# A change to a kernel

A Trainium2 kernel in Tile. Each change is traced through the code before it is run; then its result is given, and at the end why.

## The inputs

From the reference program:

~~~python
D_MODEL = 1024
BATCH = 1
SEQ = 512
DEPTH = 2
HEAD_DIM = 64
N_SLOTS = D_MODEL // HEAD_DIM
SB_HEADS = N_SLOTS // 2
SB_WIDTH = SB_HEADS * HEAD_DIM
DIFF_HEADS = N_SLOTS // 4
DIFF_VDIM = 2 * HEAD_DIM
DIFF_WIDTH = DIFF_HEADS * DIFF_VDIM
DIFF_QK_WIDTH = DIFF_HEADS * 2 * HEAD_DIM
EVEN_IN = 3 * SB_WIDTH + 2 * DIFF_QK_WIDTH + DIFF_WIDTH
DIL_HEADS = N_SLOTS
ODD_IN = 3 * DIL_HEADS * HEAD_DIM
DIL_BRANCHES = ((128, 1), (512, 4), (2048, 16))
W_MAX = 2048
Q_BLOCK = 128
NUM_BUCKETS = 32
MAX_DISTANCE = 128
D_FF = 4 * D_MODEL
PLE_DIM = 256
N_EVEN = (DEPTH + 1) // 2
N_ODD = DEPTH // 2
NORM_EPS = 1e-6
SUBLN_EPS = 1e-5
NEG = -1e30
kernel_name = "hybrid_stickbreak_diff_dilated_trunk"
_drawn_inputs = setup_inputs
def setup_inputs(seed: int = 0) -> dict:
    key = jax.random.key(seed)
    ks = jax.random.split(key, 24)
    nrm = jax.random.normal
    f32 = jnp.float32
    D = D_MODEL
    return {
        "x": nrm(ks[0], (BATCH, SEQ, D), f32),
        "p": nrm(ks[1], (DEPTH, BATCH, SEQ, PLE_DIM), f32),
        "t5_table": 0.5 * nrm(ks[2], (NUM_BUCKETS, N_SLOTS), f32),
        "w_in_even": nrm(ks[3], (N_EVEN, D, EVEN_IN), f32) * D ** -0.5,
        "w_out_even": nrm(ks[4], (N_EVEN, SB_WIDTH + DIFF_WIDTH, D), f32) * (SB_WIDTH + DIFF_WIDTH) ** -0.5,
        "lambda_q1": 0.1 * nrm(ks[5], (N_EVEN, HEAD_DIM), f32),
        "lambda_k1": 0.1 * nrm(ks[6], (N_EVEN, HEAD_DIM), f32),
        "lambda_q2": 0.1 * nrm(ks[7], (N_EVEN, HEAD_DIM), f32),
        "lambda_k2": 0.1 * nrm(ks[8], (N_EVEN, HEAD_DIM), f32),
        "subln_g": 1.0 + 0.02 * nrm(ks[9], (N_EVEN, DIFF_VDIM), f32),
        "w_in_odd": nrm(ks[10], (N_ODD, D, ODD_IN), f32) * D ** -0.5,
        "w_out_odd": nrm(ks[11], (N_ODD, DIL_HEADS * HEAD_DIM, D), f32) * (DIL_HEADS * HEAD_DIM) ** -0.5,
        "norm_mix_g": 1.0 + 0.02 * nrm(ks[12], (DEPTH, D), f32),
        "norm_mlp_g": 1.0 + 0.02 * nrm(ks[13], (DEPTH, D), f32),
        "w_mlp_up": nrm(ks[14], (DEPTH, D, D_FF), f32) * D ** -0.5,
        "w_mlp_down": nrm(ks[15], (DEPTH, D_FF, D), f32) * D_FF ** -0.5,
        "norm_ple_g": 1.0 + 0.02 * nrm(ks[16], (DEPTH, D), f32),
        "w_ple_gate": nrm(ks[17], (DEPTH, D, D), f32) * D ** -0.5,
        "w_ple_proj": nrm(ks[18], (DEPTH, PLE_DIM, D), f32) * PLE_DIM ** -0.5,
        "final_norm_g": 1.0 + 0.02 * nrm(ks[19], (D,), f32),
    }
def setup_inputs(seed=0):
    import zlib
    import numpy as np
    out = dict(_drawn_inputs(seed))
    spreads = {}
    factors = {'lambda_q1': 8.0,
     'lambda_k2': 2.956,
     'subln_g': 5.209,
     'norm_mix_g': 2.82,
     'norm_mlp_g': 2.744,
     'norm_ple_g': 8.0,
     'final_norm_g': 2.841}
    for name, (base, spread) in spreads.items():
        noise = np.random.default_rng([zlib.crc32(name.encode()), seed]).standard_normal(out[name].shape)
        drawn = base * np.exp(spread * noise) if base else spread * noise
        out[name] = __import__('jax').numpy.asarray(drawn.astype(out[name].dtype))
    for name, factor in factors.items():
        out[name] = (out[name] * factor).astype(out[name].dtype)
    return out
~~~

## The kernel

This version passes the check below. Parts that the changes do not touch are left out, as marked.

~~~python
import math
from contextlib import ExitStack
from itertools import chain
import numpy as np
import concourse.bass as bass
import concourse.tile as tile
from concourse import mybir
from concourse.masks import make_identity
from concourse._compat import with_exitstack
F32 = mybir.dt.float32
F32R = mybir.dt.float32r
I32 = mybir.dt.int32
AF = mybir.ActivationFunctionType
ALU = mybir.AluOpType
AX = mybir.AxisListType
P = 128
D = 1024
S = 512
KT = D // P
QT = S // P
HD = 64
FF = 4 * D
PLE = 256
DEPTH = 2
NORM_EPS = 1e-6
SUBLN_EPS = 1e-5
LAMBDA_INIT = 0.8 - 0.6 * math.exp(-0.3 * 0)
BIG = 1e30
UL = 640
WARM = 10
PVLAG = 2
GROUPS = ((2, 3, 0, 1), (0, 1, 2, 3))
def _bucket(dist):
    n = np.maximum(dist, 0)
    nf = np.maximum(n, 1).astype(np.float32)
    large = 16 + (np.log(nf / np.float32(16)) / np.float32(math.log(8.0)) * np.float32(16)).astype(np.int32)
    return np.where(n < 16, n, np.minimum(large, 31))
def _consts():
    d = np.arange(UL) - P
    onehot = np.zeros((32, UL), np.float32)
    b = _bucket(d)
    onehot[b, np.arange(UL)] = 1.0
    offs = np.zeros((2, UL), np.float32)
    cnt = (
        ((d >= 0) & (d <= 128)).astype(np.int64)
        + ((d >= 0) & (d <= 512) & (d % 4 == 0))
        + ((d >= 0) & (d <= 2048) & (d % 16 == 0))
    )
    offs[0] = np.where(d >= 0, 0.0, BIG)
    offs[1] = np.where(cnt > 0, -np.log(np.maximum(cnt, 1)), BIG)
    return onehot, offs
@with_exitstack
def trunk(
    ctx: ExitStack,
    tc: tile.TileContext,
    xT, pT, gvec, t5_table, lambdas, w_in, w_outa, w_outb, w_up, w_down, w_gate, w_proj,
    final_norm_g, onehot, offs, out,
):
    nc = tc.nc
    uid = [0]
    def nm(s):
        uid[0] += 1
        return f"{s}_{uid[0]}"
    cpool = ctx.enter_context(tc.tile_pool(name="cpool", bufs=1))
    dpool = ctx.enter_context(tc.tile_pool(name="dpool", bufs=1, space=bass.MemoryType.DRAM))
    wpool = ctx.enter_context(tc.tile_pool(name="wpool", bufs=2))
    apool = ctx.enter_context(tc.tile_pool(name="apool", bufs=8))
    spool = ctx.enter_context(tc.tile_pool(name="spool", bufs=8))
    psum = ctx.enter_context(tc.tile_pool(name="psum", bufs=2, space=bass.MemoryType.PSUM))
    def const(shape, name, dtype=F32):
        return cpool.tile(shape, dtype, tag=name, name=name)
    T_BUFS = {"e": 5, "tmp": 1, "tmp2": 3}
    def t2k(tag, pool=None, dtype=F32):
        return (pool or spool).tile([P, S], dtype, tag=tag, name=nm(tag), bufs=T_BUFS.get(tag, 2))
    def col(name="c"):
        return spool.tile([P, 1], F32, tag="col", name=nm(name), bufs=24)
    PS_BUFS = {"mm": 3, "sc": 2, "tp": 2, "pv": 1}
    def ps(tag):
        return psum.tile([P, S], F32, tag=tag, name=nm(tag), bufs=PS_BUFS[tag])
    wide = ["mm", "mm", "mm", "sc", "sc", "tp", "tp", "pv"]
    wide_i = [0]
    def ps_wide():
        t = ps(wide[wide_i[0] % 8])
        wide_i[0] += 1
        return t
    lo_eng = [nc.gpsimd]
    def wload(src):
        raw = wpool.tile([P, src.shape[-1]], F32, tag="raw", name=nm("raw"), bufs=2)
        nc.sync.dma_start(raw, src)
        return raw
    def wsplit(raw, i, nk, n, pool=None):
        bufs = 3 if pool is None else 4
        hi = (pool or wpool).tile([P, nk, n], F32R, tag="wh", name=nm("wh"), bufs=bufs)
        lo = (pool or wpool).tile([P, nk, n], F32R, tag="wl", name=nm("wl"), bufs=bufs)
        src = raw[:, i * nk * n:(i + 1) * nk * n].rearrange("p (k c) -> p k c", k=nk)
        nc.scalar.activation(hi, src, AF.Copy)
        if lo_eng[0] is nc.gpsimd:
            for x in range(2):
                kx = slice(x * nk // 2, (x + 1) * nk // 2)
                nc.gpsimd.tensor_tensor(lo[:, kx], src[:, kx], hi[:, kx].bitcast(F32), op=ALU.subtract)
        else:
            nc.vector.tensor_tensor(lo, src, hi.bitcast(F32), op=ALU.subtract)
        return hi, lo
    def block(src, nk, n):
        raw = wload(src)
        return [wsplit(raw, i, nk, n) for i in range(src.shape[-1] // (nk * n))]
    def mm3(acc, lh, ll, rh, rl, start, stop):
        nc.tensor.matmul(acc, lh, rh, start=start, stop=False)
        nc.tensor.matmul(acc, lh, rl, start=False, stop=False)
        nc.tensor.matmul(acc, ll, rh, start=False, stop=stop)
    def lin(acc, wh, wl, ahl, k0, nk, start=True, stop=True):
        for k in range(nk):
            ah, al = ahl[k0 + k]
            mm3(acc, wh[:, k], wl[:, k], ah, al, start and k == 0, stop and k == nk - 1)
    def lin_units(accs, ws, ahl, k0, nk, outer):
        pairs = [(i, k) for k in range(nk) for i in range(len(accs))] if outer else \
            [(i, k) for i in range(len(accs)) for k in range(nk)]
        for i, k in pairs:
            ah, al = ahl[k0 + k]
            mm3(accs[i], ws[i][0][:, k], ws[i][1][:, k], ah, al, k == 0, k == nk - 1)
            yield 2.0
    def run(units):
        for _ in units:
            pass
    def interleave(units, total, steps):
        spent, at = 0.0, 0
        for cost in units:
            spent += cost
            while at < len(steps) and at * total < spent * len(steps):
                steps[at]()
                at += 1
        for step in steps[at:]:
            step()
    last_split = []
    def split_tile(src, scale=None, bufs=8):
        hi = apool.tile([P, S], F32R, tag="hi", name=nm("hi"), bufs=bufs)
        lo = apool.tile([P, S], F32R, tag="lo", name=nm("lo"), bufs=bufs)
        if scale is None:
            nc.scalar.activation(hi, src, AF.Copy)
            nc.vector.tensor_tensor(lo, src, hi.bitcast(F32), op=ALU.subtract)
        else:
            last_split[:] = [nc.scalar.activation(hi, src, AF.Copy, scale=scale).ins]
            nc.vector.scalar_tensor_tensor(lo, src, scale, hi.bitcast(F32), op0=ALU.mult, op1=ALU.subtract)
        return hi, lo
# ... lines 145 to 159 left out
    )
    def rsqrt(y, t, mean, eps, eps_t, scale=1.0, tables=None):
        ln = nc.scalar.activation(y, mean, AF.Ln, bias=eps_t, scale=scale)
        if tables is not None:
            order(ln.ins, tables)
        nc.scalar.activation(y, y, AF.Exp, scale=-0.5)
        nc.vector.tensor_tensor(t, y, y, op=ALU.mult)
        nc.vector.scalar_tensor_tensor(t, mean, eps / scale, t, op0=ALU.add, op1=ALU.mult)
        nc.vector.scalar_tensor_tensor(y, t, 3.0 / scale, y, op0=ALU.subtract, op1=ALU.mult)
    def use_tables(after):
        ins = nc.scalar.preload_act_table_set("natural_log_exp_and_others").ins
        for a in after:
            order(ins, a)
        return ins
    def order(later, earlier):
        tc.add_manual_dep(
            later, earlier.name,
            mybir.DependencyInfo(mybir.DependencyClass.NoSync, mybir.DependencyReason.DATA),
            reason="activation tables")
    class Norm:
        def __init__(self, kind, layer):
            self.kind, self.layer, self.hl, self.acc = kind, layer, {}, None
        def done(self, k, stats=True):
            self.hl[k] = split_tile(h[k], gcol(self.kind, self.layer, k))
            if stats:
                self.stats(k)
        def stats(self, k, after=()):
            sq = t2k("e" if self.acc else "rstd")
            act = nc.scalar.activation(sq, h[k], AF.Square)
            for a in after:
                order(act.ins, a)
            if self.acc is None:
                self.acc = sq
            else:
                nc.vector.tensor_tensor(self.acc, self.acc, sq, op=ALU.add)
        def finish(self, tables=None):
            mp = ps("tp")
            hi, lo = t2k("e", dtype=F32R), t2k("e", dtype=F32R)
            nc.scalar.activation(hi, self.acc, AF.Copy)
            nc.vector.tensor_tensor(lo, self.acc, hi.bitcast(F32), op=ALU.subtract)
            nc.tensor.matmul(mp, ones_r, hi, start=True, stop=False)
            nc.tensor.matmul(mp, ones_r, lo, start=False, stop=True)
            rsqrt(self.acc, t2k("e"), mp, NORM_EPS, eps_n, tables=tables)
            return self.acc
        def parts(self):
            return [self.hl[k] for k in range(KT)]
    def newton(y, x, t):
        nc.vector.tensor_tensor(t, y, y, op=ALU.mult)
        nc.vector.scalar_tensor_tensor(t, t, -0.5, x, op0=ALU.mult, op1=ALU.mult)
        nc.vector.scalar_tensor_tensor(y, t, 1.5, y, op0=ALU.add, op1=ALU.mult)
    def rsqrt_cols(dst, x, t):
        nc.vector.tensor_scalar(dst.bitcast(I32), x.bitcast(I32), 1, None, op0=ALU.arith_shift_right)
        nc.vector.tensor_scalar(
            dst.bitcast(I32), dst.bitcast(I32), -1, 0x5F3759DF, op0=ALU.mult, op1=ALU.add)
        for _ in range(3):
            newton(dst, x, t)
    def tok_cols(rstd):
        rp = ps("tp")
        for t in range(QT):
            nc.tensor.transpose(rp[:, t * P:(t + 1) * P], rstd[:, t * P:(t + 1) * P], ident)
        rc = spool.tile([P, QT], F32, tag="rcol", name=nm("rcol"), bufs=2)
        nc.vector.tensor_scalar(rc, rp.rearrange("p (t c) -> p t c", c=P)[:, :, 0], -0.5, None, op0=ALU.mult)
        return rc
# ... lines 223 to 226 left out
    def gcol(kind, layer, k):
        j = 16 * kind + 8 * layer + k
        return gcols[:, j:j + 1]
    nc.scalar.preload_act_table_set("natural_log_exp_and_others")
    warm = ps("mm")
    for _ in range(WARM):
        nc.tensor.matmul(warm[:, 0:P], ident, ident, start=True, stop=True)
    norm = Norm(0, 0)
    raw0 = wpool.tile([P, 2 * KT * P], F32, tag="raw", name=nm("raw"), bufs=2)
    raw0v = raw0.rearrange("p (i k c) -> p i k c", i=2, k=KT)
    src0 = w_in[0, 0].rearrange("p (i k c) -> p i k c", i=2, k=KT)
    blk0 = [tuple(wpool.tile([P, KT, P], F32R, tag=t, name=nm(t), bufs=3) for t in ("wh", "wl")) for _ in range(2)]
# ... lines 239 to 244 left out
    for k in range(KT):
        norm.done(k, stats=False)
        if k in chunks:
            for i, (hi, lo) in enumerate(blk0):
                ck = chunks[k]
                nc.scalar.activation(hi[:, ck], raw0v[:, i, ck], AF.Copy)
                nc.vector.tensor_tensor(lo[:, ck], raw0v[:, i, ck], hi[:, ck].bitcast(F32), op=ALU.subtract)
    urow = dpool.tile([2, 16, UL], F32, tag="urow", name="urow")
    def prepare():
        a, b, c, d = (t2k("e") for _ in range(4))
        lamt = t2k("tmp")[:, 0:4 * HD].rearrange("p (j c) -> p j c", j=4)
        nc.sync.dma_start(d[0:32, 384:400], t5_table)
        nc.sync.dma_start(a[0:32], onehot[:, 0:512])
        nc.sync.dma_start(d[0:32, 0:128], onehot[:, 512:640])
        for l, m in enumerate((b, c)):
            nc.sync.dma_start(m[0:16], bass.AP(tensor=offs.tensor, offset=offs.offset + l * UL, ap=[[0, 16], [1, 512]]))
        nc.sync.dma_start(
            d[0:16, 128:384].rearrange("p (l c) -> p l c", l=2),
            bass.AP(tensor=offs.tensor, offset=offs.offset + 512, ap=[[0, 16], [UL, 2], [1, 128]]))
        nc.sync.dma_start(lamt, bass.AP(tensor=lambdas.tensor, offset=lambdas.offset, ap=[[0, P], [HD, 4], [1, HD]]))
        for c0, src, offm in ((0, a[0:32], (b[0:16], c[0:16])),
                              (512, d[0:32, 0:128], (d[0:16, 128:256], d[0:16, 256:384]))):
            up = ps("sc")[0:16, 0:src.shape[-1]]
            nc.tensor.matmul(up, d[0:32, 384:400], src, start=True, stop=True)
            for l in range(2):
                nc.vector.scalar_tensor_tensor(offm[l], up, -1.0, offm[l], op0=ALU.mult, op1=ALU.add)
                nc.sync.dma_start(urow[l, :, c0:c0 + src.shape[-1]], offm[l])
        nc.vector.tensor_tensor(lamt[:, 0:2, :], lamt[:, 0:2, :], lamt[:, 2:4, :], op=ALU.mult)
        lsum = const([P, 2], "lsum")
        nc.vector.reduce_sum(lsum, lamt[:, 0:2, :], axis=AX.X)
        nc.scalar.activation(lsum, lsum, AF.Exp)
        nc.vector.tensor_tensor(neglam, lsum[:, 1:2], lsum[:, 0:1], op=ALU.subtract)
        nc.vector.tensor_scalar(neglam, neglam, -LAMBDA_INIT, None, op0=ALU.add)
        nc.vector.tensor_scalar(gsub, gcols[:, 48:49], -0.5 * (D // P) * (1.0 - LAMBDA_INIT), None, op0=ALU.mult)
    pjd = dpool.tile([DEPTH, KT, P, S], F32, tag="pjd", name="pjd")
    def ple_units(layer):
        raw = wpool.tile([P, 2 * KT * P], F32, tag="raw", name=nm("raw"), bufs=2)
        nc.sync.dma_start(raw[:, 0:2 * S].rearrange("p (k c) -> p k c", k=2), pT[layer].rearrange("k p c -> p k c"))
        ph, pl = wsplit(raw, 0, 2, S)
        raw = wload(w_proj[layer])
        for c in range(2):
            wh, wl = wsplit(raw, c, 2, 512)
            for i in range(4):
                acc = ps("mm")
                sl = slice(i * P, (i + 1) * P)
                for k in range(2):
                    if layer < DEPTH - 1:
                        mm3(acc, wh[:, k, sl], wl[:, k, sl], ph[:, k], pl[:, k], k == 0, k == 1)
                    else:
                        mm3(acc, ph[:, k, sl], pl[:, k, sl], wh[:, k], wl[:, k], k == 0, k == 1)
                    yield 2.0
                t = t2k("tmp2")
                nc.scalar.activation(t, acc, AF.Copy)
                nc.sync.dma_start(pjd[layer, 4 * c + i], t)
    KLB = 2
    klz = [[const([P, S], f"klz{s}{x}", F32R) for x in range(KLB)] for s in range(2)]
    kl_i = [0]
    for x in range(KLB):
        nc.gpsimd.memset(klz[0][x][64:128].bitcast(F32), 0.0)
        nc.gpsimd.memset(klz[1][x][0:64].bitcast(F32), 0.0)
    def mixer(layer, norm, nxt):
        st = ExitStack()
        mpool = st.enter_context(tc.tile_pool(name=f"mpool{layer}", bufs=2))
        NSLOT = 13
        pth = [mpool.tile([P, NSLOT, P], F32R, tag=f"pth{i}", name=nm("pth"), bufs=1) for i in range(2)]
        ptl = [mpool.tile([P, NSLOT, P], F32R, tag=f"ptl{i}", name=nm("ptl"), bufs=1) for i in range(2)]
        for t in pth + ptl:
            nc.gpsimd.memset(t[:, 11, :].bitcast(F32), 0.0)
        pt_i = [0]
        ahl = norm.parts()
        stat = {}
        def statistics():
            if not layer:
                for k in range(KT):
                    norm.stats(k, last_split)
            stat["rstd"] = norm.finish(use_tables(sig_tail) if layer else None)
            stat["rcol"] = tok_cols(stat["rstd"])
        nblk = [0]
        def next_block():
            nblk[0] += 1
            return w_in[layer, nblk[0] - 1]
        first = []
        oT = [mpool.tile([P, S], F32, tag=f"o{k}", name=nm("o"), bufs=1) for k in range(KT)]
        def project(g, cur):
            kind = "dil" if layer else ("sb" if g < 2 else "diff")
            start = not first
            first.append(g)
            v = mpool.tile([P, QT, 512], F32R, tag="v", name=nm("v"), bufs=2)
            def values():
                raw = wload(next_block())
                banks = [ps_wide() if start else ps("mm") for _ in range(QT // 2)]
                accs = [b[:, c:c + 256] for b in banks for c in (0, 256)]
                for half in range(2):
                    wh, wl = wsplit(raw, half, 4, 256)
                    for t in range(QT):
                        for k in range(4):
                            ah, al = ahl[4 * half + k]
                            tk = slice(t * P, (t + 1) * P)
                            mm3(accs[t], ah[:, tk], al[:, tk], wh[:, k], wl[:, k],
                                half == 0 and k == 0 and t % 2 == 0, half == 1 and k == 3 and t % 2 == 1)
                            yield 1.0
                        if half == 1 and t % 2 == 1:
                            evacuate_values(t - 1, accs[t - 1])
                            evacuate_values(t, accs[t])
            def evacuate_values(t, acc):
                sc = stat["rcol"][:, t:t + 1]
                if kind == "diff":
                    src = acc
                    vh, vl = v[:, t, 0:256], v[:, t, 256:512]
                else:
                    src = acc.rearrange("p (a c) -> p a c", a=4)
                    vv = v[:, t, :].rearrange("p (a b c) -> p a b c", a=4, b=2)
                    vh, vl = vv[:, :, 0, :], vv[:, :, 1, :]
                nc.scalar.activation(vh, src, AF.Copy, scale=sc)
                nc.vector.scalar_tensor_tensor(vl, src, sc, vh.bitcast(F32), op0=ALU.mult, op1=ALU.subtract)
            heads = []
            def queries_keys():
                qscale = -0.5 * HD ** -0.5 if kind == "sb" else 0.5 * HD ** -0.5
                qk, waiting = [], []
                for isq in (True, False):
# ... lines 365 to 369 left out
                    if start and isq:
                        yield from lin_units(accs, blk, ahl, 0, KT, True)
                        waiting = accs
                        continue
                    for i, acc in enumerate(accs):
                        yield from lin_units([acc], [blk[i]], ahl, 0, KT, False)
                        if waiting:
                            statistics()
                            for x, held in enumerate(waiting):
                                evacuate(True, x, held, qk, qscale)
                            waiting = []
                        evacuate(isq, i, acc, qk, qscale)
            def evacuate(isq, i, acc, qk, qscale):
# ... lines 383 to 386 left out
                if isq:
                    qq = []
                    for a, b in ((lower, upper), (upper, lower)):
                        q = mpool.tile([P, S], F32R, tag="qq", name=nm("qq"), bufs=6)
# ... lines 391 to 394 left out
                else:
                    for s, (a, b) in enumerate(((lower, upper), (upper, lower))):
                        kl = klz[s][kl_i[0] % KLB]
                        kh = mpool.tile([P, S], F32R, tag="kh", name=nm("kh"), bufs=5)
# ... lines 399 to 411 left out
        def scores(hd, i):
            q, kh, kl = hd
            n = max(256, P * (i + 1))
            sp = ps("sc")
            qs = slice(i * P, (i + 1) * P)
            nc.tensor.matmul(sp[:, 0:n], q[:, qs], kh[:, 0:n], start=True, stop=False)
            nc.tensor.matmul(sp[:, 0:n], q[:, qs], kl[:, 0:n], start=False, stop=True)
            return sp
        def load_bias(slot):
            bt = mpool.tile([P, S], F32, tag="bias", name=nm("bias"), bufs=3)
            src = bass.AP(tensor=urow.tensor, offset=urow.offset + (layer * 16 + slot) * UL + 1, ap=[[1, P], [1, S]])
            nc.sync.dma_start(bt, src)
            return bt
        def soft(hd, bt, i):
            n = P * (i + 1)
            sp = scores(hd, i)
            e = t2k("e")
            mn, s, r = col("mn"), col("s"), col("r")
            nc.vector.tensor_tensor_reduce(
                e[:, 0:n], sp[:, 0:n], bt[:, 0:n][:, ::-1], op0=ALU.add, op1=ALU.min,
                scale=1.0, scalar=3e38, accum_out=mn)
            nc.scalar.activation(e[:, 0:n], e[:, 0:n], AF.Exp, scale=-1.0, bias=mn, accum_out=s)
            nc.vector.reciprocal(r, s)
            return e, r
        def transpose_in(e, i, pt):
            n = P * (i + 1)
            tp = ps("tp")
            for j in range(i + 1):
                nc.tensor.transpose(tp[:, j * P:(j + 1) * P], e[:, j * P:(j + 1) * P], ident)
            src = tp[:, 0:n].rearrange("p (j c) -> p j c", c=P)
            dh = pth[pt][:, i:i + 3 * i + 1:3, :]
            dl = ptl[pt][:, i:i + 3 * i + 1:3, :]
            nc.scalar.activation(dh, src, AF.Copy)
            nc.vector.tensor_tensor(dl, src, dh.bitcast(F32), op=ALU.subtract)
        def pv(parts):
            op = ps("pv")
            nmm = len(parts) * QT
            c = 0
            for j in range(QT):
                s0, q0 = (11, 256) if j == 3 else (4 * j, P * j)
                for stat, pt in parts:
                    mov = pt[:, s0:3 * j + 4, :].rearrange("p a b -> p (a b)")
                    nc.tensor.matmul(op[:, q0:S], stat(j), mov, start=c == 0, stop=c == nmm - 1)
                    c += 1
            return op
        def attend(g, kind, v, heads):
            LAG = 3
# ... lines 459 to 508 left out
            def subnorm(x):
                o = oT[2 * g + x]
                hi, rs, lo = t2k("tmp2", dtype=F32R), t2k("tmp2"), t2k("tmp2", dtype=F32R)
                nc.scalar.activation(rs, o, AF.Square)
                nc.scalar.activation(hi, rs, AF.Copy)
                nc.vector.tensor_tensor(lo, rs, hi.bitcast(F32), op=ALU.subtract)
                mp = ps("pv")
                nc.tensor.matmul(mp, ones_r, hi, start=True, stop=False)
                nc.tensor.matmul(mp, ones_r, lo, start=False, stop=True)
                rsqrt(rs, t2k("tmp2"), mp, SUBLN_EPS, eps_s, scale=float(D // P))
                nc.vector.scalar_tensor_tensor(o, o, gsub, rs, op0=ALU.mult, op1=ALU.mult)
            def step(n):
                m = n - LAG
                if 0 <= m < QT * nh:
                    transpose_in(ready.pop(m), m % QT, pts[m // QT])
                if n < QT * nh:
                    ready[n] = weights(n // QT, n % QT)
                m = n - LAG - PVLAG
                if m >= 0 and m % QT == QT - 1 and m // QT < nh:
                    combine(m // QT)
                m -= 1
                if kind == "diff" and m >= 0 and m % QT == QT - 1 and m // QT < nh:
                    subnorm(m // QT)
            return [(lambda n=n: step(n)) for n in range(QT * nh + LAG + PVLAG + (kind == "diff"))]
# ... lines 533 to 535 left out
        def spread(units, every):
            for x, cost in enumerate(units):
                if x % every == 0 and len(ohl) < 6:
                    ohl.append(split_tile(oT[tiles[len(ohl)]]))
                yield cost
        def out_first():
            ohl.extend(split_tile(oT[k]) for k in tiles[len(ohl):6])
            for c in range(4):
                for i, ws in enumerate(block(w_outa[layer, c], 6, P)):
                    acc = ps("mm")
                    yield from lin_units([acc], [ws], ohl, 0, 6, False)
                    nc.vector.tensor_tensor(h[2 * c + i], h[2 * c + i], acc, op=ALU.add)
        cur = []
        run(project(groups[0], cur))
        if layer == 0:
            prepare()
        for n, g in enumerate(groups[1:]):
            steps = attend(*cur)
            cur = []
            if layer == 0 and n == 2:
                interleave(chain(ple_units(0), project(g, cur)), 132.0, steps)
            else:
                interleave(project(g, cur), 100.0, steps)
        if layer == 0:
            interleave(chain(spread(ple_units(1), 2), out_first()), 100.0, attend(*cur))
        else:
            interleave(out_first(), 72.0, attend(*cur))
        ohl += [split_tile(oT[k]) for k in tiles[6:8]]
        for c, (wh, wl) in enumerate(block(w_outb[layer], 2, 512)):
            for i in range(4):
                acc = ps_wide()
                cs = slice(i * P, (i + 1) * P)
                lin(acc, wh[:, :, cs], wl[:, :, cs], ohl, 6, 2)
                nc.vector.tensor_tensor(h[4 * c + i], h[4 * c + i], acc, op=ALU.add)
                nxt.done(4 * c + i)
        st.close()
    def mlp(layer, fpool, norm, nxt):
        ahl = norm.parts()
        rstd = None
        NCH = 4
        for ch in range(NCH):
            uhl = []
            for c in range(4):
                blk = block(w_up[layer, 4 * ch + c], KT, P)
                accs = [ps_wide() for _ in range(2)]
                run(lin_units(accs, blk, ahl, 0, KT, ch == 0 and c == 0))
                if rstd is None:
                    rstd = norm.finish(use_tables(sig_tail) if layer == 0 else None)
                for acc in accs:
                    u = t2k("u", fpool)
                    nc.vector.scalar_tensor_tensor(u, acc, 0.0, rstd, op0=ALU.max, op1=ALU.mult)
                    nc.scalar.activation(u, u, AF.Square, scale=0.5)
                    uh = fpool.tile([P, S], F32R, tag="uh", name=nm("uh"), bufs=12)
                    ul = fpool.tile([P, S], F32R, tag="ul", name=nm("ul"), bufs=12)
                    nc.scalar.activation(uh, u, AF.Copy)
                    nc.vector.tensor_tensor(ul, u, uh.bitcast(F32), op=ALU.subtract)
                    uhl.append((uh, ul))
            for c in range(4):
                blk = block(w_down[layer, 4 * ch + c], KT, P)
                for i in range(2):
                    acc = ps_wide()
                    lin(acc, blk[i][0], blk[i][1], uhl, 0, KT)
                    nc.vector.tensor_tensor(h[2 * c + i], h[2 * c + i], acc, op=ALU.add)
                    if ch == NCH - 1:
                        nxt.done(2 * c + i)
    def ple_proj(layer, pool):
        pj = []
        for i in range(KT):
            t = pool.tile([P, S], F32, tag=f"pj{i}", name=nm("pj"), bufs=1)
            nc.sync.dma_start(t, pjd[layer, i])
            pj.append(t)
        return pj
    def ple_t(layer, fpool, pj, norm, nxt):
        ahl = norm.parts()
        for c in range(4):
            blk = block(w_gate[layer, c], KT, P)
            accs = [ps_wide() for _ in range(2)]
            run(lin_units(accs, blk, ahl, 0, KT, c == 0))
            if c == 0:
                rstd = norm.finish()
            for i, acc in enumerate(accs):
                k = 2 * c + i
                gt = t2k("gt", fpool)
                nc.vector.tensor_tensor(gt, acc, rstd, op=ALU.mult)
                sg = nc.scalar.activation(gt, gt, AF.Sigmoid, scale=-0.5)
                sig_tail[:] = [sg.ins]
                nc.vector.tensor_tensor(gt, gt, pj[k], op=ALU.mult)
                nc.vector.tensor_tensor(h[k], h[k], gt, op=ALU.add)
                nxt.done(k)
    def ple_final(layer, fpool, pj, norm):
        gb = fpool.tile([P, D], F32, tag="gb", name=nm("gb"), bufs=1)
        nc.sync.dma_start(gb, bass.AP(tensor=final_norm_g.tensor, offset=final_norm_g.offset, ap=[[0, P], [1, D]]))
        ahl = norm.parts()
        hk = []
        for t in range(QT):
            ht = fpool.tile([P, D], F32, tag=f"ht{t}", name=nm("ht"), bufs=1)
            for c in range(2):
# ... lines 633 to 635 left out
                nc.vector.tensor_copy(ht[:, 512 * c:512 * c + 512], tp)
            hk.append(ht)
        ssq = [fpool.tile([P, 3], F32, tag=f"ssq{t}", name=nm("ssq"), bufs=1) for t in range(QT)]
        done = []
        def finish(t, r, after=()):
            cp = nc.scalar.activation(hk[t][:, 0:512], hk[t][:, 0:512], AF.Copy, scale=r)
            nc.sync.dma_start(out[0, t * P:(t + 1) * P, 0:512], hk[t][:, 0:512])
            sc = nc.vector.scalar_tensor_tensor(
                hk[t][:, 512:1024], hk[t][:, 512:1024], r, gb[:, 512:1024], op0=ALU.mult, op1=ALU.mult)
            if after:
                order(cp.ins, after[0].ins)
                order(sc.ins, after[1].ins)
            nc.sync.dma_start(out[0, t * P:(t + 1) * P, 512:1024], hk[t][:, 512:1024])
        for c in range(2):
# ... lines 650 to 656 left out
            def contract(t, b, i):
                tk = slice(t * P, (t + 1) * P)
                c0, n = parts[t][i]
                wh, wl = gw[b]
                for k in range(2):
                    ah, al = ahl[2 * b + k]
                    mm3(accs[t][i][:, 0:n], ah[:, tk], al[:, tk], wh[:, k, c0:c0 + n], wl[:, k, c0:c0 + n],
                        b == 0 and k == 0, b == 3 and k == 1)
            if c == 0:
                for b in range(4):
                    for t in range(QT):
                        contract(t, b, 0)
                    if b == 1:
                        rcol = tok_cols(norm.finish())
            for t in range(QT):
                last = c == 1 and t == QT - 1
                for i, (c0, n) in enumerate(parts[t]):
                    if c == 1:
                        for b in range(4):
                            contract(t, b, i)
                    gt = t2k("gt", fpool)[:, 0:n]
                    hs = hk[t][:, 512 * c + c0:512 * c + c0 + n]
                    sg = nc.scalar.activation(gt, accs[t][i][:, 0:n], AF.Sigmoid, scale=rcol[:, t:t + 1])
                    nc.vector.tensor_tensor(gt, gt, pj[4 * c + t][:, c0:c0 + n], op=ALU.mult)
                    ad = nc.vector.tensor_tensor(hs, hs, gt, op=ALU.add)
                    nc.scalar.activation(gt, hs, AF.Square, accum_out=ssq[t][:, c + i:c + i + 1])
                if c == 0:
                    nc.gpsimd.tensor_tensor(hk[t][:, 0:512], hk[t][:, 0:512], gb[:, 0:512], op=ALU.mult)
                    continue
                m, r, w = (spool.tile([P, 1], F32, tag="fin", name=nm("fin"), bufs=6) for _ in range(3))
                sq = ssq[t]
                nc.vector.tensor_tensor(m, sq[:, 0:1], sq[:, 1:2], op=ALU.add)
                nc.vector.tensor_scalar(m, m, 1.0 / D, NORM_EPS, op0=ALU.mult, op1=ALU.add)
                if last:
                    tables = use_tables([sg.ins])
                    ln = nc.scalar.activation(r, sq[:, 2:3], AF.Ln, scale=1.0 / D, bias=m)
                    order(ln.ins, tables)
                    ex = nc.scalar.activation(r, r, AF.Exp, scale=-0.5)
                    nc.vector.scalar_tensor_tensor(m, sq[:, 2:3], 1.0 / D, m, op0=ALU.mult, op1=ALU.add)
                    newton(r, m, w)
                else:
                    rsqrt_cols(r, m, w)
                done.append((t, r))
                if t < QT - 2:
                    finish(*done.pop())
        for t, r in done[::-1]:
            finish(t, r, () if t == QT - 1 else (ex, ad))
    sig_tail = []
    for layer in range(DEPTH):
        n_mlp, n_ple, n_next = Norm(1, layer), Norm(2, layer), Norm(0, layer + 1)
        mixer(layer, norm, n_mlp)
        with tc.tile_pool(name=f"ppool{layer}", bufs=1) as ppool:
            lo_eng[0] = nc.vector
            pj = ple_proj(layer, ppool)
            with tc.tile_pool(name=f"fpool{layer}", bufs=1) as fpool:
                mlp(layer, fpool, n_mlp, n_ple)
            with tc.tile_pool(name=f"gpool{layer}", bufs=1) as gpool:
                if layer < DEPTH - 1:
                    ple_t(layer, gpool, pj, n_ple, n_next)
                else:
                    ple_final(layer, gpool, pj, n_ple)
        norm = n_next
        lo_eng[0] = nc.gpsimd
def _pack(w, rows, c0, n, subs, split_rows=False):
    t = np.stack([w[r * P:(r + 1) * P, c0:c0 + n] for r in rows], axis=1)
    if split_rows:
        t = t.reshape(P, subs, len(rows) // subs, n)
    else:
        t = t.reshape(P, len(rows), subs, n // subs).transpose(0, 2, 1, 3)
    return t.reshape(P, -1)
def _feeds(a):
    tiles = [[2 * g + d for g in gs for d in range(2)] for gs in GROUPS]
    all8 = range(KT)
    w_in = []
    for layer, w in enumerate((a["w_in_even"][0], a["w_in_odd"][0])):
        blocks = []
        for j, g in enumerate(GROUPS[layer]):
            if layer:
                q, k, v = 256 * g, D + 256 * g, 2 * D + 256 * g
            elif g < 2:
                q, k, v = 256 * g, 512 + 256 * g, 1024 + 256 * g
            else:
                q, k, v = 1536 + 256 * (g - 2), 2048 + 256 * (g - 2), 2560 + 256 * (g - 2)
            qk = [_pack(w, all8, c, 256, 2) for c in (q, k)]
            vv = [_pack(w, all8, v, 256, 2, True)]
            blocks += vv + qk if j else qk + vv
        w_in.append(blocks)
    w_out = (a["w_out_even"][0], a["w_out_odd"][0])
    up, down, gate, proj = (a[n] for n in ("w_mlp_up", "w_mlp_down", "w_ple_gate", "w_ple_proj"))
    layers = range(DEPTH)
    gs = [a[n].reshape(DEPTH * KT, P) for n in ("norm_mix_g", "norm_mlp_g", "norm_ple_g")] + [a["subln_g"]]
    onehot, offs = _consts()
    feeds = {
        "xT": a["x"][0].T.reshape(KT, P, S),
        "pT": a["p"][:, 0].transpose(0, 2, 1).reshape(DEPTH, 2, P, S),
        "gvec": np.concatenate(gs, axis=0).T,
        "t5_table": a["t5_table"],
        "lambdas": np.concatenate([a[n] for n in ("lambda_q1", "lambda_q2", "lambda_k1", "lambda_k2")], axis=0),
        "w_in": np.array(w_in),
        "w_outa": np.array([[_pack(w_out[l], tiles[l][:6], 256 * c, 256, 2) for c in range(4)] for l in layers]),
        "w_outb": np.array([_pack(w_out[l], tiles[l][6:], 0, D, 2) for l in layers]),
        "w_up": np.array([[_pack(up[l], all8, 256 * c, 256, 2) for c in range(16)] for l in layers]),
        "w_down": np.array([[_pack(down[l], range(8 * ch, 8 * ch + 8), 256 * c, 256, 2)
                             for ch in range(4) for c in range(4)] for l in layers]),
        "w_gate": np.array([[_pack(gate[0], all8, 256 * c, 256, 2) for c in range(4)],
                            [_pack(gate[1], range(4 * hf, 4 * hf + 4), 512 * c, 512, 2, True)
                             for c in range(2) for hf in range(2)]]),
        "w_proj": np.array([_pack(proj[l], range(2), 0, D, 2) for l in layers]),
        "final_norm_g": a["final_norm_g"],
        "onehot": onehot,
        "offs": offs,
    }
    return {n: np.ascontiguousarray(v) for n, v in feeds.items()}
_OUTS = [((1, S, D), "float32")]
def kernel(**inputs):
    import concourse.bacc as _bacc
    import concourse.tile as _tile
    from concourse.bass_utils import run_bass_kernel_spmd as _run
    nc = _bacc.Bacc("TRN2", target_bir_lowering=False, num_devices=1)
    arrays, args = {}, []
    for name, a in _feeds({n: np.asarray(v) for n, v in inputs.items()}).items():
        arrays[f"in_{name}_dram"] = a
        args.append(nc.dram_tensor(f"in_{name}_dram", a.shape, mybir.dt.from_np(a.dtype), kind="ExternalInput").ap())
    for i, (shape, dtype) in enumerate(_OUTS):
        dt = mybir.dt.from_np(np.dtype(dtype))
        args.append(nc.dram_tensor(f"out_{i}_dram", shape, dt, kind="ExternalOutput").ap())
    with _tile.TileContext(nc) as tc:
        trunk(tc, *args)
    r = _run(nc, [arrays], core_ids=[0])
    return r.results[0]["out_0_dram"]
~~~

## The check

Each version is built for the chip and then run in the instruction-level simulator with its race detector on. The run must end, and the outputs must be finite and agree with the reference within bounds. A version can fail by a data race, a semaphore race, a deadlock, NaN or inf, wrong values, a read of memory that it has not written, or a refusal by the build. The simulator fills memory that was never written with NaN and refuses most reads of bytes that still belong to an earlier tile. Tile gives a tile its slot at its first write; tiles of one tag take their slots in the order in which the code first writes them, while other ready work may be reordered; a deadlock over slots is found when the kernel is built.

## Change 1, to the kernel above

~~~diff
--- before.py
+++ after.py
@@ -70,8 +70,9 @@
     def const(shape, name, dtype=F32):
         return cpool.tile(shape, dtype, tag=name, name=name)
     T_BUFS = {"e": 5, "tmp": 1, "tmp2": 3}
+    mix = []
     def t2k(tag, pool=None, dtype=F32):
-        return (pool or spool).tile([P, S], dtype, tag=tag, name=nm(tag), bufs=T_BUFS.get(tag, 2))
+        return (pool or (mix[0] if tag in ("tmp", "tmp2") else spool)).tile([P, S], dtype, tag=tag, name=nm(tag), bufs=T_BUFS.get(tag, 2))
     def col(name="c"):
         return spool.tile([P, 1], F32, tag="col", name=nm(name), bufs=24)
     PS_BUFS = {"mm": 3, "sc": 2, "tp": 2, "pv": 1}
@@ -297,14 +298,16 @@
                 nc.scalar.activation(t, acc, AF.Copy)
                 nc.sync.dma_start(pjd[layer, 4 * c + i], t)
     KLB = 2
-    klz = [[const([P, S], f"klz{s}{x}", F32R) for x in range(KLB)] for s in range(2)]
     kl_i = [0]
-    for x in range(KLB):
-        nc.gpsimd.memset(klz[0][x][64:128].bitcast(F32), 0.0)
-        nc.gpsimd.memset(klz[1][x][0:64].bitcast(F32), 0.0)
     def mixer(layer, norm, nxt):
         st = ExitStack()
         mpool = st.enter_context(tc.tile_pool(name=f"mpool{layer}", bufs=2))
+        mix[:] = [mpool]
+        klz = [[mpool.tile([P, S], F32R, tag=f"klz{s}{x}", name=nm("klz"), bufs=1) for x in range(KLB)]
+               for s in range(2)]
+        for x in range(KLB):
+            nc.gpsimd.memset(klz[0][x][64:128].bitcast(F32), 0.0)
+            nc.gpsimd.memset(klz[1][x][0:64].bitcast(F32), 0.0)
         NSLOT = 13
         pth = [mpool.tile([P, NSLOT, P], F32R, tag=f"pth{i}", name=nm("pth"), bufs=1) for i in range(2)]
         ptl = [mpool.tile([P, NSLOT, P], F32R, tag=f"ptl{i}", name=nm("ptl"), bufs=1) for i in range(2)]
@@ -569,35 +572,116 @@
                 nc.vector.tensor_tensor(h[4 * c + i], h[4 * c + i], acc, op=ALU.add)
                 nxt.done(4 * c + i)
         st.close()
+    HW = S // 2
+    T1, B11, T3, B21, B22, T2, T4 = range(7)
     def mlp(layer, fpool, norm, nxt):
         ahl = norm.parts()
-        rstd = None
+        rstd = []
         NCH = 4
-        for ch in range(NCH):
-            uhl = []
+        sides = [[fpool.tile([P, S], F32, tag=f"side{x}{c}", name=nm("side"), bufs=1) for x in range(2)] for c in range(4)]
+        hidden = {}
+        def up(ch, c):
+            blk = block(w_up[layer, 4 * ch + c], KT, P)
+            accs = [ps_wide() for _ in range(2)]
+            run(lin_units(accs, blk, ahl, 0, KT, ch == 0 and c == 0))
+            if not rstd:
+                rstd.append(norm.finish(use_tables(sig_tail) if layer == 0 else None))
+            u = fpool.tile([P, 7, HW], F32, tag="u", name=nm("u"), bufs=1)
+            uh = fpool.tile([P, 7, HW], F32R, tag="uh", name=nm("uh"), bufs=5)
+            ul = fpool.tile([P, 7, HW], F32R, tag="ul", name=nm("ul"), bufs=5)
+            for i, acc in enumerate(accs):
+                ui = u[:, B11 + 2 * i:B11 + 2 * i + 2].rearrange("p a c -> p (a c)")
+                nc.vector.scalar_tensor_tensor(ui, acc, 0.0, rstd[0], op0=ALU.max, op1=ALU.mult)
+                nc.scalar.activation(ui, ui, AF.Square, scale=0.5)
+            parts = slice(0, 7)
+            if ch < NCH - 1:
+                nc.vector.tensor_tensor(
+                    u[:, T1:T3 + 1:2], u[:, B11:B22 + 1:3], u[:, T3:T3 + 1].to_broadcast([P, 2, HW]), op=ALU.subtract)
+                nc.vector.scalar_tensor_tensor(
+                    u[:, T2], u[:, T1], -1.0, u[:, B22], op0=ALU.mult, op1=ALU.subtract)
+                nc.vector.scalar_tensor_tensor(
+                    u[:, T4], u[:, T2], -1.0, u[:, B21], op0=ALU.mult, op1=ALU.subtract)
+            else:
+                parts = slice(B11, B22 + 1)
+            nc.scalar.activation(uh[:, parts], u[:, parts], AF.Copy)
+            nc.vector.tensor_tensor(ul[:, parts], u[:, parts], uh[:, parts].bitcast(F32), op=ALU.subtract)
+            hidden[ch, c] = (uh, ul)
+        def down(ch, c):
+            raw = wload(w_down[layer, 4 * ch + c])
+            rv = raw.rearrange("p (s k c) -> p s (k c)", s=4, k=4)
+            A12, A22, S3, A11 = range(4)
+            sums = fpool.tile([P, 3, S], F32, tag="sums", name=nm("sums"), bufs=1)
+            S1, S2, S4 = range(3)
+            nc.vector.tensor_tensor(sums[:, S1], rv[:, S3], rv[:, A22], op=ALU.add)
+            nc.vector.tensor_tensor(sums[:, S2], sums[:, S1], rv[:, A11], op=ALU.add)
+            nc.vector.tensor_tensor(rv[:, S3], rv[:, S3], rv[:, A11], op=ALU.add)
+            nc.vector.tensor_tensor(sums[:, S4], sums[:, S2], rv[:, A12], op=ALU.add)
+            def split(src):
+                n = src.shape[1]
+                if n == 2:
+                    hi, lo = (wpool.tile([P, 2, 4, P], F32R, tag=t, name=nm(t), bufs=3) for t in ("wh", "wl"))
+                else:
+                    hi, lo = (fpool.tile([P, 1, 4, P], F32R, tag=t, name=nm(t), bufs=2) for t in ("w1h", "w1l"))
+                src = src.rearrange("p s (k c) -> p s k c", k=4)
+                nc.scalar.activation(hi, src, AF.Copy)
+                nc.vector.tensor_tensor(lo, src, hi.bitcast(F32), op=ALU.subtract)
+                return hi, lo
+            us = [hidden[ch, k] for k in range(4)]
+            banks = [ps_wide() for _ in range(4)]
+            def product(bank, half, w, x, t, start, stop):
+                wh, wl = w
+                acc = banks[bank][:, half * HW:half * HW + HW]
+                for k, (uh, ul) in enumerate(us):
+                    mm3(acc, wh[:, x, k], wl[:, x, k], uh[:, t], ul[:, t], start and k == 0, stop and k == 3)
+            def total(x, bank):
+                if ch == 0:
+                    nc.scalar.activation(sides[c][x], banks[bank], AF.Copy)
+                else:
+                    nc.vector.tensor_tensor(sides[c][x], sides[c][x], banks[bank], op=ALU.add)
+            w = split(sums[:, S1:S2 + 1])
+            product(0, 0, w, 0, T1, True, False)
+            product(0, 1, w, 1, T2, False, True)
+            total(0, 0)
+            w = split(rv[:, S3:A11 + 1])
+            product(1, 0, w, 0, T3, True, False)
+            product(1, 1, w, 1, B11, False, True)
+            total(1, 1)
+            product(2, 1, split(sums[:, S4:S4 + 1]), 0, B22, True, False)
+            w = split(rv[:, A12:A22 + 1])
+            product(2, 0, w, 0, B21, False, True)
+            nc.vector.tensor_tensor(h[2 * c], h[2 * c], banks[2], op=ALU.add)
+            product(3, 0, w, 1, T4, True, True)
+            nc.vector.tensor_tensor(h[2 * c + 1][:, 0:HW], h[2 * c + 1][:, 0:HW], banks[3][:, 0:HW], op=ALU.subtract)
+        def side_sums(c):
+            left, right = slice(0, HW), slice(HW, S)
+            (s1t1, s2t2), (s3t3, a11b11) = ((x[:, left], x[:, right]) for x in sides[c])
+            h12, h21, h22 = h[2 * c][:, right], h[2 * c + 1][:, left], h[2 * c + 1][:, right]
+            for dst, x, op in ((s2t2, a11b11, ALU.add), (h12, s2t2, ALU.add), (s3t3, s2t2, ALU.add),
+                               (h21, s3t3, ALU.subtract), (h12, s1t1, ALU.add), (s3t3, s1t1, ALU.add),
+                               (h22, s3t3, ALU.subtract)):
+                nc.vector.tensor_tensor(dst, dst, x, op=op)
+        def down_last(c):
+            blk = block(w_down[layer, 4 * (NCH - 1) + c], KT, P)
+            uhl = [tuple(x[:, B11 + 2 * i:B11 + 2 * i + 2].rearrange("p a c -> p (a c)") for x in hidden[NCH - 1, k])
+                   for k in range(4) for i in range(2)]
+            for i in range(2):
+                acc = ps_wide()
+                lin(acc, blk[i][0], blk[i][1], uhl, 0, KT)
+                nc.vector.tensor_tensor(h[2 * c + i], h[2 * c + i], acc, op=ALU.add)
+                nxt.done(2 * c + i)
+        for c in range(4):
+            up(0, c)
+        for ch in range(1, NCH):
+            up(ch, 0)
             for c in range(4):
-                blk = block(w_up[layer, 4 * ch + c], KT, P)
-                accs = [ps_wide() for _ in range(2)]
-                run(lin_units(accs, blk, ahl, 0, KT, ch == 0 and c == 0))
-                if rstd is None:
-                    rstd = norm.finish(use_tables(sig_tail) if layer == 0 else None)
-                for acc in accs:
-                    u = t2k("u", fpool)
-                    nc.vector.scalar_tensor_tensor(u, acc, 0.0, rstd, op0=ALU.max, op1=ALU.mult)
-                    nc.scalar.activation(u, u, AF.Square, scale=0.5)
-                    uh = fpool.tile([P, S], F32R, tag="uh", name=nm("uh"), bufs=12)
-                    ul = fpool.tile([P, S], F32R, tag="ul", name=nm("ul"), bufs=12)
-                    nc.scalar.activation(uh, u, AF.Copy)
-                    nc.vector.tensor_tensor(ul, u, uh.bitcast(F32), op=ALU.subtract)
-                    uhl.append((uh, ul))
-            for c in range(4):
-                blk = block(w_down[layer, 4 * ch + c], KT, P)
-                for i in range(2):
-                    acc = ps_wide()
-                    lin(acc, blk[i][0], blk[i][1], uhl, 0, KT)
-                    nc.vector.tensor_tensor(h[2 * c + i], h[2 * c + i], acc, op=ALU.add)
-                    if ch == NCH - 1:
-                        nxt.done(2 * c + i)
+                down(ch - 1, c)
+            for c in range(1, 4):
+                up(ch, c)
+                if ch == NCH - 1:
+                    side_sums(c)
+        side_sums(0)
+        for c in range(4):
+            down_last(c)
     def ple_proj(layer, pool):
         pj = []
         for i in range(KT):
@@ -705,16 +789,15 @@
     for layer in range(DEPTH):
         n_mlp, n_ple, n_next = Norm(1, layer), Norm(2, layer), Norm(0, layer + 1)
         mixer(layer, norm, n_mlp)
-        with tc.tile_pool(name=f"ppool{layer}", bufs=1) as ppool:
-            lo_eng[0] = nc.vector
-            pj = ple_proj(layer, ppool)
-            with tc.tile_pool(name=f"fpool{layer}", bufs=1) as fpool:
-                mlp(layer, fpool, n_mlp, n_ple)
-            with tc.tile_pool(name=f"gpool{layer}", bufs=1) as gpool:
-                if layer < DEPTH - 1:
-                    ple_t(layer, gpool, pj, n_ple, n_next)
-                else:
-                    ple_final(layer, gpool, pj, n_ple)
+        lo_eng[0] = nc.vector
+        with tc.tile_pool(name=f"fpool{layer}", bufs=1) as fpool:
+            mlp(layer, fpool, n_mlp, n_ple)
+        with tc.tile_pool(name=f"gpool{layer}", bufs=1) as gpool:
+            pj = ple_proj(layer, gpool)
+            if layer < DEPTH - 1:
+                ple_t(layer, gpool, pj, n_ple, n_next)
+            else:
+                ple_final(layer, gpool, pj, n_ple)
         norm = n_next
         lo_eng[0] = nc.gpsimd
 def _pack(w, rows, c0, n, subs, split_rows=False):
@@ -724,6 +807,9 @@
     else:
         t = t.reshape(P, len(rows), subs, n // subs).transpose(0, 2, 1, 3)
     return t.reshape(P, -1)
+def _pack4(w, r0, c0):
+    t = w[r0 * P:(r0 + 8) * P, c0:c0 + 2 * P].reshape(4, 2, P, 2, P)
+    return np.stack([t[:, j, :, i].transpose(1, 0, 2) for i, j in ((0, 1), (1, 1), (1, 0), (0, 0))], axis=1).reshape(P, -1)
 def _feeds(a):
     tiles = [[2 * g + d for g in gs for d in range(2)] for gs in GROUPS]
     all8 = range(KT)
@@ -756,8 +842,8 @@
         "w_outa": np.array([[_pack(w_out[l], tiles[l][:6], 256 * c, 256, 2) for c in range(4)] for l in layers]),
         "w_outb": np.array([_pack(w_out[l], tiles[l][6:], 0, D, 2) for l in layers]),
         "w_up": np.array([[_pack(up[l], all8, 256 * c, 256, 2) for c in range(16)] for l in layers]),
-        "w_down": np.array([[_pack(down[l], range(8 * ch, 8 * ch + 8), 256 * c, 256, 2)
-                             for ch in range(4) for c in range(4)] for l in layers]),
+        "w_down": np.array([[_pack(down[l], range(8 * ch, 8 * ch + 8), 256 * c, 256, 2) if ch == 3 else
+                             _pack4(down[l], 8 * ch, 256 * c) for ch in range(4) for c in range(4)] for l in layers]),
         "w_gate": np.array([[_pack(gate[0], all8, 256 * c, 256, 2) for c in range(4)],
                             [_pack(gate[1], range(4 * hf, 4 * hf + 4), 512 * c, 512, 2, True)
                              for c in range(2) for hf in range(2)]]),
~~~

### Trace

1. Hunks in order.
- `t2k`: tags `tmp`, `tmp2` move from `spool` to `mix[0]`, the current `mpool`.
- `klz`: four [128,512] tiles and their memsets move from `cpool` into `mpool`, per layer.
- `mlp`: the down projection becomes a seven-product scheme. The `fpool` tags are now `side*` (8), `u` (1), `uh`/`ul` (5 each, [128,7,256]), `sums`, `w1h`/`w1l`. It uses four `ps_wide` banks per `down`, and `wh`/`wl` of shape [128,2,4,128].
- Layer loop: `ppool` is dropped and `pj` is loaded into `gpool`.
- `_pack4` and `w_down`: new layout for ch 0 to 2.

2. Is `mix[0]` set before use? `tmp` is taken in `prepare()`, `tmp2` in `ple_units` and `subnorm`, all called inside `mixer` after `mix[:] = [mpool]`. `attend`, `weights` and `combine` are partly left out, but they nest in `mixer`. Each layer rezeroes its `klz` halves. The writes of the other halves in `evacuate` are left out.

3. Packing. `t` has axes (k, j, p, i, c), where the hidden tile is 2k+j and the output tile is 2c+i. `t[:, j, :, i].transpose(1, 0, 2)` is (p,k,c). Stacking gives s0=(i0,j1), s1=(i1,j1), s2=(i1,j0), s3=(i0,j0), so A12, A22, `S3`=A21, A11 with Aij as output i, hidden j. The view `"p (s k c) -> p s (k c)"` gives c = 2048/16 = 128. `up(ch, c)` makes hidden tiles 8ch+2c+i, so `hidden[ch, k]` pairs with k.

4. Slots of `u`. For i=0 the write is `u[:, 1:3]`: slot 1 = B11, slot 2 = B12 (the slot named T3). For i=1 it is slots 3, 4 = B21, B22. The subtract writes `u[:, 0:3:2]` from `u[:, 1:5:3]` (slots 1, 4) minus broadcast slot 2. So T1 = B11−B12 and T3 = B22−B12.

5. Does slot 2 get overwritten while still needed? Both output rows read slot 2, and row 1 also writes it. Row 0 streams first and writes only slot 0. Row 1 writes element e of slot 2 after reading element e. `tensor_tensor` has no two-port mode in the Trainium skill's "VectorE: DVE Perf Modes", so there is one ascending stream. Each old value is read before it is replaced. Next, T2 = −T1−B22 = B12−B11−B22 and T4 = −T2−B21. All seven slots are written before `uh[:, 0:7]` copies them. For ch 3 only slots 1:5 are copied, and `down_last` reads only 1:5.

6. Algebra. Write a,b,c,d = A11,A12,A21,A22 and w,x,y,z = B11,B12,B21,B22. S1=c+d, S2=a+c+d, S3=a+c (computed after S1 has read A21), S4=a+b+c+d.
- C11 should be aw+by. The left half of bank 2 adds by only. `side_sums` has destinations `s2t2`, `h12`, `s3t3`, `h21`, `h22`, and no `h[2c][:, left]`. `a11b11` is used only in `s2t2 += a11b11`. The term aw never reaches C11.
- C12: S4·z + U + S1T1, with U = S2(x−w−z)+aw and S1T1 = (c+d)(w−x). The w terms give −(a+c+d)+a+(c+d) = 0. The x terms give a. The z terms give b. The result is ax+bz, which is correct.
- C21 = −d·T4 − (S3T3+U), with T4 = w+z−x−y and V = S3T3+U = (a+c)(z−x)+(a+c+d)(x−w−z)+aw = dx − (c+d)w − dz. Then −V = −dx+(c+d)w+dz and −dT4 = −dw−dz+dx+dy. The sum is cw+dy, which is correct.
- C22 = −(V+S1T1) = −dx+(c+d)w+dz−(c+d)w+(c+d)x = cx+dz, which is correct.

7. Could aw enter C11 elsewhere? `product(1, 1, w, 1, B11, ...)` puts it in the right half of bank 1, and `total(1, 1)` moves that to `sides[c][1]`. Bank 2's left half receives only `product(2, 0, w, 0, B21, False, True)`. `down_last` adds only ch 3. So for tokens 0 to 255 and even output tiles, the hidden tiles 0, 2, 4, … 22 are missing from the MLP sum, 12 of 32. With `norm_mlp_g` scaled by 2.744 and the activation squared, this is a large finite error in both layers.

8. PSUM flags. The first product in a bank has `start=True`. By the Trainium skill's "PSUM — Partial Sum Buffer", this clears the written-bits of the whole bank on the quadrants written. The second half, with `start=False`, first overwrites and then accumulates. Each bank has one start, so no group is clobbered, including bank 2, where the right half goes first. Banks 0 to 2 are read whole after both halves are written. Bank 3 is read only at `[:, 0:HW]`, which is the part written.

9. PSUM slots. Four consecutive `wide` entries take at most 3 `mm`, 2 `sc`, 2 `tp` or 1 `pv`, all within `PS_BUFS`. The index stays even: mixer 8 plus its own even counts, `up` 2, `down` 4. Each bank is released by its `total` or add, which does not need a later bank.

10. `uh`/`ul` with bufs=5. `up(0,0..3)` takes 4 slots and `up(1,0)` takes the fifth. The four `down(0,c)` calls read `hidden[0,*]` and come before `up(1,1)`, which then finds slots free. Live after `up(1,3)`: 4, and `up(2,0)` makes 5. At ch 3, `down(2,*)` precedes `up(3,1)`. No wait closes on itself.

11. `wh`/`wl` bufs=3: `down` takes three in order, each released by its products. The shape is 4 KiB, equal to [128,8,128]. `w1h` holds one tile per `down`. `sums` (bufs 1) is released after the S4 split. `raw` is held to the A12/A22 split, with a second slot free. `u` (bufs 1) is released by the `ul` subtract.

12. `sides`: written at ch 0 by a full-bank Copy and added to at ch 1 and 2. `side_sums(1..3)` and `side_sums(0)` come after `down(2,*)`. `nxt.done` follows both. `rstd[0]` lives in tag `rstd` (2 slots), and the next norm takes the other slot.

13. Space per partition in KiB. `fpool`: sides 16, `u` 7, `uh` 35, `ul` 35, `sums` 6, `w1h`/`w1l` 8, total 107. Alongside it: `wpool` 16+12+12 = 40, `apool` 32, `spool` `e` 10 and `rstd` 4 plus columns, and `h` 16 plus small constants whose lines are left out. That is 209 against about 208 usable in the Trainium skill's "SBUF — State Buffer". In bytes: 109568+40960+32768+14336+16384 = 214016. The figure 224−16 KiB is 212992, so the sum is 1024 over before `col` (24 slots), `rcol`, `fin`, `ident` and `ones_r` (512 each). The old MLP phase held 52+16+8+8 = 84 KiB where the new one holds 107. `h` is counted as eight [128,512] fp32 tiles, as its `[:, HW:S]` slices and eight indices require. Its pool is left out, but it is live throughout.

14. Weighing. The missing A11·B11 term gives wrong values on every schedule, but only if the build succeeds. The tiles summed in step 13, `h` included, alone exceed the usable figure by about 1 KiB, and the constants and column tiles add more. A refusal for space comes before any run. The usable figure is approximate, so wrong values rank a close second. The forecast is a build refusal for SBUF space at `fpool`.

Verdict before the run: the build refuses it (chance of passing: 3 in 100).

### Result

The version was refused by the build.

~~~text
ValueError: Not enough space for pool "fpool0" with 107 kb per partition, max_allocated=0 in MemoryType.SB. There was 102.46875 kb per partition left
  Pool allocated at kernel.py:793
  line 870, in kernel: trunk(tc, *args)
~~~

## Trying a fix

Step 13 found it: the message asks 107 kb for `fpool0`, its total exactly, with 102.46875 left, so 4.53125 must go. `w1h`/`w1l` cost 8, though `wh`/`wl` fit that tile. Steps 6 and 7 found the hidden second fault: C11 lacks `a11b11`.

~~~diff
--- before.py
+++ after.py
@@ -618,9 +618,5 @@
             nc.vector.tensor_tensor(sums[:, S4], sums[:, S2], rv[:, A12], op=ALU.add)
             def split(src):
-                n = src.shape[1]
-                if n == 2:
-                    hi, lo = (wpool.tile([P, 2, 4, P], F32R, tag=t, name=nm(t), bufs=3) for t in ("wh", "wl"))
-                else:
-                    hi, lo = (fpool.tile([P, 1, 4, P], F32R, tag=t, name=nm(t), bufs=2) for t in ("w1h", "w1l"))
+                hi, lo = (wpool.tile([P, src.shape[1], 4, P], F32R, tag=t, name=nm(t), bufs=3) for t in ("wh", "wl"))
                 src = src.rearrange("p s (k c) -> p s k c", k=4)
                 nc.scalar.activation(hi, src, AF.Copy)
@@ -659,5 +655,5 @@
             for dst, x, op in ((s2t2, a11b11, ALU.add), (h12, s2t2, ALU.add), (s3t3, s2t2, ALU.add),
                                (h21, s3t3, ALU.subtract), (h12, s1t1, ALU.add), (s3t3, s1t1, ALU.add),
-                               (h22, s3t3, ALU.subtract)):
+                               (h22, s3t3, ALU.subtract), (h[2 * c][:, left], a11b11, ALU.add)):
                 nc.vector.tensor_tensor(dst, dst, x, op=op)
         def down_last(c):
~~~

`fpool` falls to 99 KiB, 3.46875 below the space left. Each `down` now takes four `wh`/`wl` pairs from three slots; the fourth waits only for the bank 0 products, which come earlier, so no cycle forms. `gpool` has the 16 KiB of `pj` but also the 16 KiB moved out of the outer pools. The added term completes C11. Left-out uses of `tmp2` and rounding in the seven-product sums remain as risks. Chance of passing: 86 in 100.

The patched version passed the check.

The run confirms that the patched version builds, ends and agrees with the reference; it was not run on a chip. Both hunks were run together, so neither is proven alone. The patch cures the space fault and completes the seven-product scheme. It gives up the separate double buffer of `w1h` and `w1l`: the last `wh`/`wl` pair of each `down` must now wait for the bank 0 products. The check found no other fault.

## Why change 1 failed

A pool must fit in the SBUF left by the pools already open. That rule comes from the message, which sets the sum over all the tags of `fpool0` against the space that was left. Before the change, `u`, `uh` and `ul` took 4 + 24 + 24 = 52 KiB, and no side sums or seven-slot operands were held.

The second rule is that of the block product: C11 = A11·B11 + A12·B21. The old `lin` accumulated all hidden tiles of a chunk into each output bank, so no term could be missed. In the seven-product form each product has to be added, directly or through a sum such as `s2t2`, to each output block that needs it. The failing version does not do so for C11, and its wrong values are not run.

On a chip. The build refuses this version, so no program exists and nothing reaches a chip.

The trace in hindsight. Step 13 decided it, and its `fpool` total holds. Its margin of 1024 bytes was a lower bound: the message gives 4.53125 KiB, or 4640 bytes. It settles step 14's doubt whether the pool fits, but it does not print the usable figure itself.

Step 13 inferred the 16 KiB of `h` from slices, because its allocation is left out, and it did not sum the constants and column tiles. Step 9's parity remark and step 2's `klz` writes also rested on left-out lines. The term missing in steps 6 and 7 is the one that the patched version adds in `side_sums`.

To carry over. When a change enlarges an SBUF pool, sum, for each tag, the bytes per partition of its largest tile × `bufs`, and add every pool still open, against about 208 KiB usable per partition. A sum that reaches the limit before the small constant and column tiles are counted points to a refusal ahead of any arithmetic fault.
